# A change to a kernel

A Trainium2 kernel in raw Bass. Each change is traced through the code before it is run; then its result is given, and at the end why.

## The inputs

From the reference program:

~~~python
D_MODEL = 1024
BATCH = 1
SEQ = 1024
DEPTH = 2
DEC_BATCH = 8
DEC_SEQ = 16
PAST_LEN = 512
CHUNK = 64
META = 16
N_A_LAYERS = DEPTH // 2
N_B_LAYERS = DEPTH - N_A_LAYERS
A_HEADS = 4
A_DQK = D_MODEL // (2 * A_HEADS)
A_DV = D_MODEL // A_HEADS
A_QK = A_HEADS * A_DQK
A_V = A_HEADS * A_DV
A_IN = 2 * A_QK + 2 * A_V + 2 * A_HEADS
B_HEAD_DIM = 64
B_Q_HEADS = D_MODEL // B_HEAD_DIM
B_KV_HEADS = 4
B_GROUP = B_Q_HEADS // B_KV_HEADS
WINDOW = 128
WINDOW_CHUNKS = WINDOW // CHUNK
ROPE_THETA = 10000.0
D_FF = -(-8 * D_MODEL // (3 * 256)) * 256
EPS = 1e-6
F_BIAS_LO = 3.0
F_BIAS_HI = 6.0
kernel_name = 'yoco_mlstm_swa_sink_stream_step'
_drawn_inputs = setup_inputs
def setup_inputs(seed: int = 0) -> dict:
    key = jax.random.key(seed)
    ks = jax.random.split(key, 32)
    nrm = lambda k, shape, s: jax.random.normal(k, shape, jnp.float32) * s
    gain = lambda k, shape: 1.0 + 0.02 * jax.random.normal(k, shape, jnp.float32)
    f_bias = jnp.linspace(F_BIAS_LO, F_BIAS_HI, A_HEADS, dtype=jnp.float32)[None, :]
    a_b_gate = jnp.concatenate([nrm(ks[20], (N_A_LAYERS, A_HEADS), 0.1),
                                f_bias + nrm(ks[21], (N_A_LAYERS, A_HEADS), 0.1)], axis=-1)
    return {
        'x_prompt': nrm(ks[0], (BATCH, SEQ, D_MODEL), 1.0),
        'x_sample': nrm(ks[1], (DEC_BATCH, DEC_SEQ, D_MODEL), 1.0),
        'state_c': nrm(ks[2], (DEC_BATCH, N_A_LAYERS, A_HEADS, A_DQK, A_DV), 0.1),
        'state_n': nrm(ks[3], (DEC_BATCH, N_A_LAYERS, A_HEADS, A_DQK), 0.5),
        'state_m': nrm(ks[4], (DEC_BATCH, N_A_LAYERS, A_HEADS), 0.5),
        'cache_meta_k': nrm(ks[5], (DEC_BATCH, META, B_KV_HEADS, B_HEAD_DIM), 1.0),
        'cache_meta_v': nrm(ks[6], (DEC_BATCH, META, B_KV_HEADS, B_HEAD_DIM), 1.0),
        'cache_win_k': nrm(ks[7], (DEC_BATCH, WINDOW, B_KV_HEADS, B_HEAD_DIM), 1.0),
        'cache_win_v': nrm(ks[8], (DEC_BATCH, WINDOW, B_KV_HEADS, B_HEAD_DIM), 1.0),
        'meta_tokens': nrm(ks[9], (META, D_MODEL), 1.0),
        'norm_mix': gain(ks[10], (DEPTH, D_MODEL)),
        'norm_ffn': gain(ks[11], (DEPTH, D_MODEL)),
        'w_gate_up': nrm(ks[12], (DEPTH, D_MODEL, 2 * D_FF), D_MODEL ** -0.5),
        'w_down': nrm(ks[13], (DEPTH, D_FF, D_MODEL), D_FF ** -0.5),
        'a_w_in': nrm(ks[14], (N_A_LAYERS, D_MODEL, A_IN), D_MODEL ** -0.5),
        'a_b_gate': a_b_gate,
        'a_g_head': gain(ks[15], (N_A_LAYERS, A_V)),
        'a_w_out': nrm(ks[16], (N_A_LAYERS, A_V, D_MODEL), A_V ** -0.5),
        'g_kv': gain(ks[17], (D_MODEL,)),
        'w_kv': nrm(ks[18], (D_MODEL, 2 * B_KV_HEADS * B_HEAD_DIM), D_MODEL ** -0.5),
        'b_w_q': nrm(ks[19], (N_B_LAYERS, D_MODEL, B_Q_HEADS * B_HEAD_DIM), D_MODEL ** -0.5),
        'b_sinks': nrm(ks[22], (N_B_LAYERS, B_Q_HEADS), 0.5),
        'b_w_o': nrm(ks[23], (N_B_LAYERS, B_Q_HEADS * B_HEAD_DIM, D_MODEL), (B_Q_HEADS * B_HEAD_DIM) ** -0.5),
        'g_final': gain(ks[24], (D_MODEL,)),
    }
def setup_inputs(seed=0):
    import zlib
    import numpy as np
    out = dict(_drawn_inputs(seed))
    spreads = {}
    factors = {'norm_ffn': 3.058,
     'a_g_head': 4.907,
     'g_kv': 8.095,
     'b_sinks': 25.877,
     'g_final': 8.077,
     'cache_meta_k': 8.0,
     'cache_meta_v': 8.0}
    for name, (base, spread) in spreads.items():
        noise = np.random.default_rng([zlib.crc32(name.encode()), seed]).standard_normal(out[name].shape)
        drawn = base * np.exp(spread * noise) if base else spread * noise
        out[name] = __import__('jax').numpy.asarray(drawn.astype(out[name].dtype))
    for name, factor in factors.items():
        out[name] = (out[name] * factor).astype(out[name].dtype)
    return out
~~~

## The kernel

This version passes the check below. Parts that the changes do not touch are left out, as marked.

~~~python
from contextlib import ExitStack
import numpy as np
import concourse.bass as bass
from concourse import mybir
from concourse.alu_op_type import AluOpType as ALU
F32 = mybir.dt.float32
F32R = mybir.dt.float32r
ACT = mybir.ActivationFunctionType
AX_X = mybir.AxisListType.X
ds = bass.ds
P = 128
D = 1024
KD = D // P
META, SEQ, NB, TS = 16, 1024, 8, 16
NS = NB * TS
T = META + SEQ + NS
T_S = META + SEQ
TOK_ALL = [(0, 400), (400, 384), (784, 384)]
TOK_REAL = [(META + 384 * c, 384) for c in range(3)]
HA, DQK, DV = 4, 128, 256
# ... lines 21 to 23 left out
CHUNK, WINDOW, PAST = 64, 128, 512
EPS = 1e-6
SCORE_SCALE = HD ** -0.5
MCH = 128
# ... lines 28 to 41 left out
def _build(nc, a, ctx, upto):
# ... lines 43 to 47 left out
        return nc.alloc_sbuf_tensor_at(name, shape, dt, offset=offset), offset + (n + 31) // 32 * 32
    def sb(name, shape, dt=F32):
        t, base[0] = at(name, shape, dt, base[0])
        return t
# ... lines 52 to 79 left out
    psum = ctx.enter_context(nc.psum_tensor("psum", [P, 8, 512], F32))
# ... lines 81 to 85 left out
    S = dict(locals())
# ... lines 87 to 89 left out
class Ffn:
    def __init__(self, nc, a, s, name, layer, gain, parity, base, early, tok, before=None):
# ... lines 92 to 116 left out
        self.after = {x: self.z[x] + n for x, n in counts.items()}
# ... lines 118 to 144 left out
    def weight_hi(self, act, p):
        r = self.raw_of(p)
        act.wait_ge(self.w_loaded[r], self.z["w_loaded"][r] + 16 * (p // 2 + 1))
        act.activation(self.s["wh"][:, self.slot(p), :], self.s["raw"][:, r, :], ACT.Copy).then_inc(self.w_hi, 1)
# ... lines 149 to 165 left out
    def x_split(self, act, c):
        s = self.s
        t0, nt = self.tok[c]
        for k in range(KD):
            act.activation(s["xh"][:, k, t0:t0 + nt], s["h"][:, k, t0:t0 + nt], ACT.Copy,
                           scale=s["gains"][:, self.gain, k:k + 1]).then_inc(self.x_hi, 1)
    def squares(self, act, c):
        t0, nt = self.tok[c]
# ... lines 174 to 179 left out
    def sums(self, eng, c):
        t0, nt = self.tok[c]
        acc = self.acc[:, t0:t0 + nt]
        for k in range(1, KD):
# ... lines 184 to 187 left out
            eng.tensor_tensor(acc, acc, self.sq[:, n % 2, 0:nt], ALU.add).then_inc(self.x_sum, 1)
    def x_low(self, dve, c, k):
        s = self.s
        t0, nt = self.tok[c]
        dve.wait_ge(self.x_hi, self.z["x_hi"] + 8 * c + k + 1)
        dve.scalar_tensor_tensor(s["xl"][:, k, t0:t0 + nt], s["h"][:, k, t0:t0 + nt], s["gains"][:, self.gain, k:k + 1],
                                 s["xh"][:, k, t0:t0 + nt].bitcast(F32), ALU.mult, ALU.subtract).then_inc(self.x_lo, 1)
    def scalar(self, act, x_free, h_ready):
        s, tok = self.s, self.tok
        h, xh, gains, psum = s["h"], s["xh"], s["gains"], s["psum"]
# ... lines 198 to 263 left out
        psum, xh, xl, wh, wl, weight_tile = s["psum"], s["xh"], s["xl"], s["wh"], s["wl"], s["weight_tile"]
# ... lines 265 to 271 left out
        def gate_up(p, c, bank, entering=False):
# ... lines 273 to 360 left out
    def vector(self, dve, after=None):
        s, tok = self.s, self.tok
        h, xh, xl, gains, psum, rstd = s["h"], s["xh"], s["xl"], s["gains"], s["psum"], s["rstd"]
# ... lines 364 to 377 left out
        def product(n2, c, evac):
# ... lines 379 to 382 left out
            dve.tensor_tensor(x, x, self.gate[:, n2 % 2, t0:t0 + nt], ALU.mult).then_inc(self.hid, 1)
# ... lines 384 to 434 left out
class Mid:
# ... lines 436 to 439 left out
        self.psum, self.ident, self.gains, self.rstd = (s[x] for x in ("psum", "ident", "gains", "rstd"))
# ... lines 441 to 450 left out
        self.last = [max(g for g, x in enumerate(self.groups) if x[0] == p) for p in range(self.NP_W)]
# ... lines 452 to 463 left out
        self.st, place = at("mid_stats", [P, 2, 8, 4], F32, place)
# ... lines 465 to 479 left out
        self.rows = (row0, row1, row2)
# ... lines 481 to 492 left out
        self.after = {x: n if x == "w_loaded" else n + counts.get(x, 0) for x, n in self.z.items()}
# ... lines 494 to 529 left out
        t0 = (T_S if dec else META) + CHUNK * (d if dec else i)
# ... lines 531 to 584 left out
    def weight_scale(self, pool, p):
        pool.wait_ge(self.w_loaded[self.raw_of(p)], self.z["w_loaded"][self.raw_of(p)] + self.loads_before(p))
        v = self.raw[:, self.raw_of(p), :].rearrange("p (k n) -> p k n", k=KD)
        pool.tensor_tensor(v, v, self.gains[:, 3 if p % 6 < 2 else 4, :].unsqueeze(2).to_broadcast([P, KD, P]),
                           ALU.mult).then_inc(self.w_scaled, 1)
    def weight_hi(self, act, p):
# ... lines 591 to 604 left out
        act.activation(self.wh[:, self.wslot[p], :], self.raw[:, self.raw_of(p), :], ACT.Copy).then_inc(self.w_hi, 1)
# ... lines 606 to 611 left out
    def sync(self, sp):
# ... lines 613 to 619 left out
        with nc.allow_non_contiguous_dma("sinks"):
            for j in range(2):
                sp.dma_start(self.sink[CHUNK * j:CHUNK * j + CHUNK, 0, :], sinks[0:1, j, :].to_broadcast([CHUNK, 8]))\
                    .then_inc(self.first_ld, 16)
                for b in range(4):
                    q = 2 * TS * b + TS * j
                    sp.dma_start(self.sinkd[q:q + TS, 0, :], sinks[0:1, j, :].to_broadcast([TS, 8])).then_inc(self.first_ld, 16)
# ... lines 627 to 637 left out
        def store_rows(pair, x, items):
# ... lines 639 to 641 left out
            for j in items:
                sp.wait_ge(self.rowc, k + j + 1)
                if j == 0:
                    sp.dma_start(a[m][0].rearrange("t h d -> t (h d)")[:, cols], self.rows[0][0:META, :])\
                        .then_inc(self.row_st[0], 16)
                    if x == 1:
                        sp.wait_ge(self.x_sum, self.z["x_sum"] + 22)
                        for mp in range(2):
                            for hf in range(2):
                                q = CHUNK * mp + 32 * hf
                                sp.dma_start(self.vm[q:q + META, pair, HD * hf:HD * hf + HD],
                                             self.rows[0][0:META, HD * hf:HD * hf + HD]).then_inc(self.vml, 16)
# ... lines 654 to 656 left out
                else:
                    for b in range(NB):
                        sp.dma_start(a[d][b, WINDOW - TS:WINDOW].rearrange("t h d -> t (h d)")[:, cols],
                                     self.rows[2][TS * b:TS * b + TS, :]).then_inc(self.row_st[2], 16)
# ... lines 661 to 710 left out
    def gpsimd(self, pool):
        def sums(c):
            t0, nt = TOK_ALL[c]
            acc = self.acc[:, t0:t0 + nt]
            for k in range(1, KD):
# ... lines 716 to 719 left out
                pool.tensor_tensor(acc, acc, self.sq[:, n % 2, 0:nt], ALU.add).then_inc(self.x_sum, 1)
# ... lines 721 to 779 left out
    def scalar(self, act):
        f = self.f
        psum, flat = self.psum, self.flat
        def x_split(c):
            t0, nt = TOK_ALL[c]
            act.wait_ge(f.dn_evac, 24 * (f.passes - 1) + 8 * (c + 1))
            for k in range(KD):
                act.activation(self.xh[:, k, t0:t0 + nt], self.h[:, k, t0:t0 + nt], ACT.Copy).then_inc(self.x_hi, 1)
# ... lines 788 to 811 left out
        def step_hi(z):
# ... lines 813 to 815 left out
            act.activation(self.xh[:, 4:8, t0:t0 + CHUNK], self.ogt[:, z % 2], ACT.Copy).then_inc(self.shi, 1)
        def meta_v_rden(z):
# ... lines 818 to 826 left out
            act.activation(self.rb[:], flat[:, RD:RD + 2 * P], ACT.Copy).then_inc(self.pmc, 1)
# ... lines 828 to 841 left out
        def chunk_hi(c):
            t0, nt = TOK_REAL[c]
            act.wait_ge(self.og_ld[c], 16)
            act.activation(self.xh[:, 0:4, t0:t0 + nt], self.xl[:, 0:4, t0:t0 + nt].bitcast(F32), ACT.Copy).then_inc(self.chi, 1)
# ... lines 846 to 886 left out
    def bank(self, g):
        return g if g < 6 else g % 3
    def tensor(self, pe):
        f = self.f
        psum, flat, ident = self.psum, self.flat, self.ident
# ... lines 892 to 1009 left out
        def values(z):
# ... lines 1011 to 1023 left out
            else:
# ... lines 1025 to 1029 left out
                for mp in range(2):
                    rows = slice(CHUNK * mp, CHUNK * mp + CHUNK)
# ... lines 1032 to 1056 left out
        t0, nt = TOK_ALL[c]
# ... lines 1058 to 1069 left out
    def vector(self, dve):
        psum, flat = self.psum, self.flat
        def tables(c):
# ... lines 1073 to 1078 left out
            for x in (self.cosr, self.sinr):
                dve.tensor_tensor(x[:, t0:t0 + nt], x[:, t0:t0 + nt], r, ALU.mult).then_inc(self.rst, 1)
        def leave(g):
            dve.wait_ge(self.done, g + 1)
            if g >= self.NPROJ:
# ... lines 1084 to 1086 left out
                dve.tensor_tensor(x, x, psum[:, self.bank(g), 0:nt], ALU.add).then_inc(self.evac, 1)
# ... lines 1088 to 1095 left out
            if n % 6 == 1:
                dst = self.kv[:, 1, t0:t0 + nt] if n == 1 else self.stg[:, t0:t0 + nt]
                dve.tensor_tensor(dst, psum[:, self.bank(g), 0:nt], self.rstd[:, t0:t0 + nt], ALU.mult).then_inc(self.evac, 1)
            else:
                dve.tensor_tensor(self.stg[:, t0:t0 + nt], psum[:, self.bank(g), 0:nt], self.cosr[:, t0:t0 + nt], ALU.mult).then_inc(self.rope, 1)
        def leave_rope(g):
# ... lines 1102 to 1107 left out
            dve.tensor_tensor(self.swp[:, 0:nt], self.swp[:, 0:nt], self.sinr[:, t0:t0 + nt], ALU.mult).then_inc(self.rope, 1)
            dve.wait_ge(self.rope, 2 * k)
            x = self.stg[:, t0:t0 + nt]
            if n < 2 or n >= 6:
                dst = self.kv[:, 0, t0:t0 + nt] if n == 0 else x
                dve.tensor_tensor(dst, x, self.swp[:, 0:nt], ALU.add).then_inc(self.evac, 1)
# ... lines 1114 to 1124 left out
        def place_rows(pair, x, items):
            k = 3 * (2 * pair + x)
            for j in items:
# ... lines 1128 to 1134 left out
                dve.tensor_copy(self.rows[j][0:n, :], flat[0:n, o:o + P]).then_inc(self.rowc, 1)
# ... lines 1136 to 1169 left out
        def maxima(z):
# ... lines 1171 to 1173 left out
            pairs = lambda x: x.rearrange("p (hf mp) -> p mp hf", mp=2)
# ... lines 1175 to 1181 left out
            dve.scalar_tensor_tensor(units(st[:, u, 1, :]), units(st[:, u, 0, :]), -SCORE_SCALE,
                                     pairs(sink[:, 1, 4 * pair:4 * pair + 4]), ALU.mult, ALU.min).then_inc(self.neg, 1)
            dve.wait_ge(self.neg, z + 1)
            dve.tensor_tensor(units(st[:, u, 4, :]), pairs(sink[:, 0, 4 * pair:4 * pair + 4]), units(st[:, u, 1, :]), ALU.add)\
                .then_inc(self.dsk, 1)
        def denominators(z):
# ... lines 1188 to 1190 left out
            dve.tensor_tensor(self.st[:, u, 6, :], self.st[:, u, 3, :], self.st[:, u, 5, :], ALU.add).then_inc(self.den, 1)
# ... lines 1192 to 1198 left out
        for g in range(self.NG):
# ... lines 1200 to 1214 left out
            if g == 6:
                dve.wait_ge(self.first_ld, 16 * 12)
                dve.tensor_scalar(self.sink[:, 1, :], self.sink[:, 0, :], -1.0, None, ALU.mult).then_inc(self.rst, 1)
                dve.tensor_scalar(self.sinkd[:, 1, :], self.sinkd[:, 0, :], -1.0, None, ALU.mult).then_inc(self.rst, 1)
# ... lines 1219 to 1230 left out
def front(nc, a, s):
    at, sem, psum, ident, ones, h = s["at"], s["sem"], s["psum"], s["ident"], s["ones"], s["h"]
# ... lines 1233 to 1236 left out
    E1 = DV + 1
    place = [s["x_end"]]
    def sb(name, shape, dt=F32):
        t, place[0] = at("fr_" + name, shape, dt, place[0])
        return t
    CW = 400
    tmp = sb("tmp", [P, 4, CW])
    dgt, _ = at("fr_diag", [P, 4, P], F32, place[0])
    grow, _ = at("fr_small_rows", [6 * KD + NB * HA, P], F32, place[0] + 4 * P * 4)
    hnc = sb("hn_loaded", [P, 2, CW])
    n_in, n_out, n_rows = sb("n_in", [P, NB, HA]), sb("n_out", [P, NB * HA + HA]), sb("n_rows", [NB * HA + HA, P])
    col = sb("cols", [P, 10, 2, HA])
    ssx = sb("sums_x", [P, 10])
    small = sb("small", [P, 2, 8])
    bg = sb("gate_bias", [HA, 2])
    sm = sb("state_m", [HA, NB])
    shared = place[0]
    exb = sb("exp", [P, 2, T])
    sib = sb("state_scale", [P, 2, T])
    qkv = sb("qkv", [P, 2, 4, MCH])
    CS = sb("decode_state", [P, NB, E1])
    C = sb("state", [P, 2, E1])
    va = sb("v_ones", [P, 2, E1])
    kw = sb("k_weighted", [P, 2, MCH])
    pr = sb("weights", [P, 2, MCH])
    qs = sb("q_scaled", [P, 2, MCH])
# ... lines 1263 to 1270 stand in the diff
    place[0] = shared + 2 * T * 4
    bb, mm, t1, keep, nm = (sb(x, [HA, T]) for x in ("cumulated", "stabiliser", "t1", "keep", "neg_m"))
    rows = sb("rows", [36, T])
# ... lines 1274 to 1281 left out
    for hd in range(HA):
# ... lines 1283 to 1287 left out
    last_group = [max(g for g, (n, c) in enumerate(groups) if n == t) for t in range(NT)]
    first_group = [min(g for g, (n, c) in enumerate(groups) if n == t) for t in range(NT)]
    S0, HG = 18, 12
    O0, OUT0 = first_group[17], first_group[25]
# ... lines 1292 to 1300 stand in the diff
        return None, None
    def stores_on(t, upto):
        return sum(1 for g in range(upto + 1) if g % 4 == t and tiles[groups[g][0]][0] in ("q", "k", "v", "o")
# ... lines 1304 to 1322 left out
    ktd, vsd, numd, updd, backd = (sem("fr_pe_" + x) for x in ("k_turned", "v_scores", "num", "update", "h_turned"))
    kwd, ssq, hsd = (sem("fr_act_" + x) for x in ("k_weighted", "squares", "h_turned"))
    vad, prd, qsd, aden, den, rden, msd, facd, hnd, cup = (sem("fr_dve_" + x) for x in (
# ... lines 1326 to 1330 left out
    kwmd, csp, csu = sem("fr_act_seq_k"), sem("fr_pe_seq_update"), sem("fr_dve_seq_state")
    cs_ld, cs_st, c_st = sem("fr_states_loaded"), sem("fr_states_stored"), sem("fr_c_stored")
# ... lines 1333 to 1344 left out
    CH = list(TOK_ALL)
    XT = [("meta", 0, META)] + [("prompt", META + P * i, P) for i in range(8)] + [("sample", T_S, P)]
# ... lines 1347 to 1349 left out
    with nc.Block() as block:
        @block.sync
        def _(sp):
            def load_x(i):
                kind, t0, n = XT[i]
                src = {"meta": a["meta_tokens"], "sample": a["x_sample"].rearrange("b t d -> (b t) d")}.get(kind)
                if src is None:
# ... lines 1357 to 1371 left out
            def store_tmp(g):
# ... lines 1373 to 1379 left out
                elif kind == "o" and n - 17 < SPILL:
# ... lines 1381 to 1396 left out
            def load_rows(hd):
                u = hd % 2
                if hd >= 2:
                    sp.wait_ge(csu, NB * (hd - 1))
# ... lines 1401 to 1404 left out
                sp.dma_start(sib[:, u, :], row_d[1, hd].rearrange("(x t) -> x t", x=1).to_broadcast([P, T]))\
                    .then_inc(si_ld[u], 16)
            def load_qkv(e):
# ... lines 1408 to 1415 left out
                sp.dma_start(qkv[:, e % 2, :, 0:n], qkv_d[hd, :, :, t0:t0 + n].rearrange("j p t -> p j t"))\
                    .then_inc(qkv_ld[e % 2], 16)
            def load_states(hd):
                if hd:
                    sp.wait_ge(cs_st, 16 * hd)
                sp.dma_start(CS[:, :, 0:DV], a["state_c"][:, 0, hd].rearrange("b d e -> d b e")).then_inc(cs_ld, 16)
            def store_states(hd):
                sp.wait_ge(csu, NB * (hd + 1))
                sp.dma_start(a["c_s"][:, 0, hd].rearrange("b d e -> d b e"), CS[:, :, 0:DV]).then_inc(cs_st, 16)
            def store_c(hd):
                sp.wait_ge(cup, 9 * (hd + 1))
                sp.dma_start(a["c_p"][0, 0, hd], C[:, hd % 2, 0:DV]).then_inc(c_st, 16)
# ... lines 1428 to 1443 left out
            for w, c in (("win_k_s", "cache_win_k"), ("win_v_s", "cache_win_v")):
                sp.dma_start(a[w][:, 0:WINDOW - TS], a[c][:, TS:WINDOW]).then_inc(wcopy, 16)
            for g in range(NG + 1):
# ... lines 1447 to 1459 left out
                if g == 12:
                    sp.wait_ge(rd, 5)
                    with nc.allow_non_contiguous_dma("small"):
                        sp.dma_start(a["m_p"].rearrange("b a h -> h (a b)"), mm[:, T_S - 1:T_S]).then_inc(m_out, 16)
                        sp.dma_start(a["m_s"].rearrange("b a h -> h (a b)"), mm[:, T_S + TS - 1:T:TS]).then_inc(m_out, 16)
# ... lines 1465 to 1478 left out
                if st is not None:
# ... lines 1480 to 1491 left out
                        store_hn(10 * hd + 9)
                        store_states(hd)
                    if st == 3 and hd:
# ... lines 1495 to 1501 stand in the diff
                if g == O0 + 3 * SPILL + 3:
                    for t in range(4):
                        sp.wait_ge(tst[t], 16 * stores_on(t, O0 + 3 * SPILL - 1))
# ... lines 1505 to 1507 left out
                    sp.wait_ge(c_st, 16 * HA)
# ... lines 1509 to 1520 left out
        def _(act):
            for n, g in enumerate((a["norm_mix"][0], a["a_g_head"][0], a["norm_ffn"][0], a["g_kv"],
# ... lines 1523 to 1528 left out
            def w_split(n):
# ... lines 1530 to 1532 left out
                act.activation(wh[:, slot_of(n), :], raw[:, n % 2, :], ACT.Copy).then_inc(w_hi, 1)
            def x_squares(c):
                act.wait_ge(x_in[c], 16 * len(CHUNK_X[c]))
                for i in CHUNK_X[c]:
# ... lines 1537 to 1539 left out
                    act.activation(psum[0:n, NBK[0]:NBK[1] + 1, :].rearrange("p b c -> p (b c)"), xin[0:n, i, :], ACT.Square,
                                   accum_out=ssx[0:n, i:i + 1]).then_inc(sqd, 1)
            def x_split(c, src, gain, base):
                t0, nt = CH[c]
                for k in range(KD):
                    act.activation(xh[:, k, t0:t0 + nt], src[:, k, t0:t0 + nt], ACT.Copy,
                                   scale=1.0 if gain is None else gains[:, gain, k:k + 1]).then_inc(xhi, 1)
            def x_root(c):
                t0, nt = CH[c]
                act.wait_ge(tot, CHUNK_X[c][-1] + 1)
                act.activation(rstd[:, t0:t0 + nt], psum[:, UB, 0:nt], ACT.Sqrt, scale=1.0 / D,
                               bias=epsc[:, 0:1]).then_inc(root, 1)
            def exps(hd, lo, hi):
                u = hd % 2
                for st in range(lo, hi):
                    t0, n = STEPS[st]
                    act.activation(exb[0:n, u, t0:t0 + n], exb[0:n, u, t0:t0 + n], ACT.Exp,
                                   bias=col[0:n, st, 0, hd:hd + 1]).then_inc(exa, 1)
            def back(e):
# ... lines 1559 to 1565 left out
                act.activation(hs[:, e % 2, :, 0:n],
                               psum[:, KB, P:3 * P].rearrange("p (j t) -> p j t", j=2)[:, :, 0:n], ACT.Copy)\
                    .then_inc(hsd, 1)
            def squares(e):
# ... lines 1570 to 1574 left out
                act.activation(junk[0:n, :], psum[0:n, NBK[e % 2], 0:DV], ACT.Square, scale=small[0:n, e % 2, 2:3],
                               accum_out=small[0:n, e % 2, 3:4]).then_inc(ssq, 1)
            def weighted(e):
# ... lines 1578 to 1580 left out
                act.wait_ge(exm, 4 * hd + (1 if st == 0 else 2 if st < 5 else 3))
                if e >= 2:
                    act.wait_ge(updd, e - 1)
                last = t0 + n - 1
# ... lines 1585 to 1596 stand in the diff
            act.wait_ge(gnd, 2)
            act.wait_ge(placed, 8)
            x_split(0, h, 0, 0)
            w_split(1)
# ... lines 1601 to 1612 left out
            act.activation(t1[:], t1[:], ACT.Exp, scale=-1.0).then_inc(ra, 1)
# ... lines 1614 to 1619 left out
            act.activation(rows[32:32 + HA, :], mm[:], ACT.Exp, scale=-1.0).then_inc(ra, 1)
            w_split(5)
            for g in range(15, NG + 1):
# ... lines 1623 to 1627 left out
                if st is not None:
# ... lines 1629 to 1631 left out
                    if st >= 2:
                        back(e - 2)
                    if st <= 8:
                        weighted(e)
# ... lines 1636 to 1645 stand in the diff
                            act.wait_ge(nm_ld[(hd + 1) % 2], 16 * ((hd + 1) // 2 + 1))
                        exps(hd + 1, 2 * (st - 3), 2 * (st - 3) + 2)
                for n in range(6, NT):
                    if g == first_group[n] - 2:
                        w_split(n)
                if g >= NG - 2 and g < NG:
                    act.wait_ge(done, last_group[NT - 3 + g - (NG - 2)] + 1)
                    f.weight_hi(act, g - (NG - 2))
                if O0 <= g - 1 < OUT0:
                    i = (g - 1) % 4
# ... lines 1656 to 1662 stand in the diff
                    c = g - (OUT0 - 2)
                    act.wait_ge(done, OUT0 - 2 + c)
                    if c == 0:
                        act.wait_ge(og_ld, 16 * SPILL)
# ... lines 1667 to 1672 left out
        def _(pool):
# ... lines 1674 to 1682 left out
            def w_split(n):
                pool.wait_ge(w_hi, n + 1)
                for half in range(2):
                    v = slice(512 * half, 512 * half + 512)
                    pool.tensor_tensor(wl[:, slot_of(n), v], raw[:, n % 2, v], wh[:, slot_of(n), v].bitcast(F32),
                                       ALU.subtract).then_inc(w_lo, 1)
            def masks(hd, part):
                u = hd % 2
                if part == 0:
                    pool.wait_ge(exa, 10 * hd + 1)
                    x = exb[0:META, u, 0:META]
                    pool.affine_select(out=x, in_=x, compare_op=ALU.is_ge, fill=0.0, base=0, pattern=[[1, META]],
                                       channel_multiplier=-1).then_inc(exm, 1)
                elif part < 3:
                    pool.wait_ge(exa, 10 * hd + 1 + 4 * part)
                    t0 = META + 4 * MCH * (part - 1)
                    x = exb[:, u, t0:t0 + 4 * MCH].rearrange("p (c t) -> p c t", t=MCH)
                    pool.affine_select(out=x, in_=x, compare_op=ALU.is_ge, fill=0.0, base=0,
                                       pattern=[[0, 4], [1, MCH]], channel_multiplier=-1).then_inc(exm, 1)
                else:
                    pool.wait_ge(exa, 10 * hd + 10)
                    x = exb[:, u, T_S:T]
# ... lines 1705 to 1707 left out
                    x = exb[:, u, T_S:T].rearrange("p (b t) -> p b t", t=TS)
                    pool.affine_select(out=x, in_=x, compare_op=ALU.is_ge, fill=0.0, base=0,
                                       pattern=[[-TS, NB], [0, TS]], channel_multiplier=1).then_inc(exm, 1)
# ... lines 1711 to 1719 left out
            pool.memset(keep[:, META:T_S:MCH], 0.0).then_inc(kept, 1)
            pool.memset(keep[:, T_S:T:TS], 0.0).then_inc(kept, 1)
            pool.memset(rows[:], 0.0).then_inc(kept, 1)
            w_split(4)
            w_split(5)
            for g in range(15, NG + 1):
                hd, st = ml(g)
                if g == 17:
# ... lines 1728 to 1731 left out
                    pool.memset(qm[:], 0.0).then_inc(qmz, 1)
                    pool.memset(va[:, :, DV:E1], 1.0).then_inc(vao, 1)
                    for part in range(4):
                        masks(0, part)
                if st is not None:
# ... lines 1737 to 1760 left out
        def _(pe):
            pe.wait_ge(const, 5)
            def turn_x(c):
                pe.wait_ge(x_in[c], 16 * len(CHUNK_X[c]))
                for i in CHUNK_X[c]:
                    n = XT[i][2]
                    for half in range(2):
# ... lines 1768 to 1770 left out
                        for k in range(4):
                            x = pe.transpose(psum[:, KB + u % 2, k * P:k * P + n],
                                             xin[0:n, i, (4 * half + k) * P:(4 * half + k + 1) * P], ident[0:n, 0:n])
                        x.then_inc(turned, 1)
            def totals(c):
# ... lines 1776 to 1778 left out
                for i in CHUNK_X[c]:
                    n = XT[i][2]
                    pe.wait_ge(dgd, i + 1)
                    pe.matmul(psum[:, UB, t:t + n], ones[0:n, :], dgt[0:n, i - CHUNK_X[c][0], 0:n], start=True, stop=True)\
                        .then_inc(tot, 1)
                    t += n
            def group(g):
# ... lines 1786 to 1792 left out
                for k in range(KD):
                    if n == 0:
                        pe.wait_ge(xlo, 8 * c + k + 1)
                    elif n == 25 and k % 3 == 0:
                        pe.wait_ge(xlp, 3 * c + k // 3 + 1)
                    elif n == 25:
                        pe.wait_ge(xlo, 24 + 5 * c + k - k // 3)
                    for m, (w, x) in enumerate(((hi, xh), (hi, xl), (lo, xh))):
# ... lines 1801 to 1803 left out
            def back(e):
                st = e % 10
                n = STEPS[st][1]
# ... lines 1807 to 1812 stand in the diff
                    x = pe.transpose(psum[:, KB, P + j * P:P + j * P + n], hn[0:n, e % 2, j * P:(j + 1) * P], ident[0:n, 0:n])
                x.then_inc(backd, 1)
            def front_part(e):
# ... lines 1816 to 1820 left out
                    pe.wait_ge(kwd, e)
                if e and st == 0:
                    pe.wait_ge(hsd, e)
# ... lines 1824 to 1829 stand in the diff
                    .then_inc(vsd, 1)
            def values(e):
                hd, st = e // 10, e % 10
                n = STEPS[st][1]
                u = e % 2
                num = psum[0:n, NBK[u], 0:E1]
                pe.wait_ge(prd, e + 1)
# ... lines 1837 to 1871 stand in the diff
            group(0)
            totals(0)
            group(1)
# ... lines 1875 to 1882 left out
            for g in range(6, NG):
                hd, st = ml(g)
                if g == 17:
                    pe.wait_ge(ra, 4)
                    pe.wait_ge(rd, 9)
                    for i, (t0, n) in enumerate(STEPS):
                        x = pe.transpose(psum[0:n, KB, i * 36:i * 36 + 36], rows[:, t0:t0 + n], ident[0:36, 0:36])
                    x.then_inc(rows_pe, 1)
                if st is not None:
                    e = 10 * hd + st
                    if st >= 2:
                        back(e - 2)
                    if st <= 9:
# ... lines 1896 to 1908 stand in the diff
        @block.vector
        def _(dve):
            def place_x(c):
                for i in CHUNK_X[c]:
                    kind, t0, n = XT[i]
                    for half in range(2):
                        u = 2 * i + half
                        dve.wait_ge(turned, u + 1)
                        dve.tensor_copy(h[:, 4 * half:4 * half + 4, t0:t0 + n],
                                        psum[:, KB + u % 2, :].rearrange("p (k t) -> p k t", k=4)[:, :, 0:n])\
                            .then_inc(placed, 1)
            def diag(c):
                for i in CHUNK_X[c]:
# ... lines 1922 to 1925 left out
                    dve.tensor_scalar(dgt[0:n, i - CHUNK_X[c][0], 0:n], ident[0:n, 0:n], ssx[0:n, i:i + 1], None, ALU.mult)\
                        .then_inc(dgd, 1)
            def x_low(c, src, gain, base):
                t0, nt = CH[c]
                for k in range(KD):
                    if gain is None and k % 3 == 0:
# ... lines 1932 to 1934 left out
                    if gain is None:
                        dve.tensor_tensor(xl[:, k, t0:t0 + nt], x, hi, ALU.subtract).then_inc(xlo, 1)
                    else:
                        dve.scalar_tensor_tensor(xl[:, k, t0:t0 + nt], x, gains[:, gain, k:k + 1], hi, ALU.mult,
# ... lines 1939 to 1944 left out
            def leave(g):
# ... lines 1946 to 1950 left out
                if kind == "gate":
                    for half, dst in enumerate((gi, gf)):
                        x = dve.tensor_tensor(dst[:, t0:t0 + nt], psum[32 * half:32 * half + HA, g % DB, 0:nt],
                                              rstd[0:HA, t0:t0 + nt], ALU.mult)
                    x.then_inc(freed, 1)
                elif kind == "out":
                    dve.tensor_tensor(h[:, j, t0:t0 + nt], h[:, j, t0:t0 + nt], o, ALU.add).then_inc(freed, 1)
                else:
# ... lines 1959 to 1962 left out
                    if kind == "q":
                        dve.scalar_tensor_tensor(tmp[:, g % 4, 0:nt], o, QSCALE, rstd[:, t0:t0 + nt], ALU.mult, ALU.mult)\
                            .then_inc(freed, 1)
                    else:
                        dve.tensor_tensor(tmp[:, g % 4, 0:nt], o, rstd[:, t0:t0 + nt], ALU.mult).then_inc(freed, 1)
            def gated(g):
# ... lines 1969 to 1974 left out
                if j >= SPILL:
                    dst = og[:, j, t0:t0 + nt]
                    if k == 3 * SPILL:
# ... lines 1978 to 1980 left out
                        dve.wait_ge(c_st, 16 * HA)
                dve.scalar_tensor_tensor(dst, tmp[:, g % 4, 0:nt], gains[:, 1, j:j + 1], hnc[:, k % 2, 0:nt],
                                         ALU.mult, ALU.mult).then_inc(ogs, 1)
            def row_step(i):
                if i == 0:
                    dve.wait_ge(smalls, 32)
                    dve.wait_ge(freed, 7)
                    dve.tensor_scalar(gf[:], gf[:], bg[:, 1:2], None, ALU.add).then_inc(aden, 1)
                    dve.tensor_scalar(gi[:], gi[:], bg[:, 0:1], None, ALU.add).then_inc(aden, 1)
                    dve.wait_ge(aden, 1)
                    dve.scalar_tensor_tensor(t1[:], gf[:], -1.0, gf[:], ALU.mult, ALU.max).then_inc(rd, 1)
                elif i == 1:
# ... lines 1993 to 1998 left out
                    dve.tensor_tensor_scan(bb[:], keep[:], gf[:], 0.0, ALU.mult, ALU.add).then_inc(rd, 1)
                elif i == 2:
                    dve.tensor_tensor_scan(mm[:, 0:T_S], gf[:, 0:T_S], gi[:, 0:T_S], 0.0, ALU.add, ALU.max).then_inc(rd, 1)
                    for b in range(NB):
                        w = slice(T_S + b * TS, T_S + (b + 1) * TS)
                        x = dve.tensor_tensor_scan(mm[:, w], gf[:, w], gi[:, w], sm[:, b:b + 1], ALU.add, ALU.max)
                    x.then_inc(rd, 1)
                elif i == 3:
# ... lines 2007 to 2011 left out
                    dve.tensor_tensor(v(t1[:, META:T_S], MCH), v(nm[:, META:T_S], MCH),
                                      mm[:, META - 1:T_S - 1:MCH].unsqueeze(2).to_broadcast([HA, NMC, MCH]), ALU.add)\
                        .then_inc(rd, 1)
                    dve.tensor_tensor(v(t1[:, T_S:T], TS), v(nm[:, T_S:T], TS),
                                      sm[:].unsqueeze(2).to_broadcast([HA, NB, TS]), ALU.add).then_inc(rd, 1)
                else:
                    dve.tensor_tensor(rows[0:HA, :], gi[:], bb[:], ALU.subtract).then_inc(rd, 1)
            def ab(e):
# ... lines 2020 to 2023 left out
                if e >= 2:
                    dve.wait_ge(updd, e - 1)
                else:
                    dve.wait_ge(vao, 1)
                dve.tensor_copy(va[0:n, u, 0:DV], psum[0:n, VB, 0:DV]).then_inc(vad, 1)
                dve.wait_ge(exm, 4 * hd + (1 if st == 0 else 2 if st < 5 else 3 if st < 9 else 4))
                dve.tensor_tensor(pr[0:n, u, 0:n], psum[0:n, VB, 2 * P:2 * P + n], exb[0:n, hd % 2, t0:t0 + n], ALU.mult)\
                    .then_inc(prd, 1)
                if st == 0:
                    dve.wait_ge(si_ld[hd % 2], 16 * (hd // 2 + 1))
                if st < 9:
                    dve.tensor_tensor(qs[:, u, 0:n], qkv[:, u, 0, 0:n], sib[:, hd % 2, t0:t0 + n], ALU.mult).then_inc(qsd, 1)
# ... lines 2036 to 2044 stand in the diff
                u = e % 2
                dve.wait_ge(ssq, e + 1)
                dve.tensor_scalar(small[0:n, u, 4:5], small[0:n, u, 3:4], 1.0 / DV, EPS, ALU.mult, ALU.add).then_inc(msd, 1)
            def normal(e):
# ... lines 2049 to 2051 left out
                dve.tensor_tensor(small[0:n, u, 6:7], small[0:n, u, 5:6], small[0:n, u, 2:3], ALU.mult).then_inc(facd, 1)
# ... lines 2053 to 2055 left out
                dve.tensor_scalar(hn[0:n, u, :], psum[0:n, NBK[u], 0:DV], small[0:n, u, 6:7], None, ALU.mult)\
                    .then_inc(hnd, 1)
            def dens(e):
# ... lines 2059 to 2061 left out
                x = psum[0:n, NBK[u], DV:E1]
                dve.wait_ge(numd, e + 1)
                dve.tensor_scalar(small[0:n, u, 1:2], x, -1.0, col[0:n, st, 1, hd:hd + 1], ALU.mult, ALU.max)\
                    .then_inc(aden, 1)
                dve.wait_ge(aden, e + 4)
                dve.tensor_tensor(small[0:n, u, 1:2], x, small[0:n, u, 1:2], ALU.max).then_inc(den, 1)
                dve.wait_ge(den, e + 1)
                dve.reciprocal(small[0:n, u, 2:3], small[0:n, u, 1:2]).then_inc(rden, 1)
            def state(e):
# ... lines 2071 to 2094 stand in the diff
            place_x(0)
            diag(0)
            dve.wait_ge(gnd, 2)
            x_low(0, h, 0, 0)
# ... lines 2099 to 2124 left out
            for g in range(13, NG + 1):
# ... lines 2126 to 2131 left out
                if g == 17:
                    dve.wait_ge(rows_pe, 1)
                    v = psum[:, KB, 0:360].rearrange("p (c x) -> p c x", x=36)
# ... lines 2135 to 2138 left out
                if st is not None:
                    e = 10 * hd + st
                    if st <= 9:
                        ab(e)
                    if 1 <= st <= 10:
                        means(e - 1)
# ... lines 2145 to 2154 stand in the diff
                        dve.tensor_copy(n_out[:, NB * HA + hd:NB * HA + hd + 1], C[:, hd % 2, DV:E1]).then_inc(nco, 1)
                if OUT0 - 2 <= g <= OUT0:
                    c = g - (OUT0 - 2)
                    x_low(c, og, None, 24 + 8 * c)
# ... lines 2159 to 2161 left out
def final(nc, a, s):
    at, sem, psum, ident, ones, h = s["at"], s["sem"], s["psum"], s["ident"], s["ones"], s["h"]
# ... lines 2164 to 2171 left out
    with nc.Block() as block:
# ... lines 2173 to 2208 left out
        def _(dve):
            dve.wait_ge(gl, 16)
            def mean_square(i):
                dve.wait_ge(sqr, 2 * i + 2)
                dve.tensor_tensor(ss[:, i, 2:3], ss[:, i, 0:1], ss[:, i, 1:2], ALU.add).then_inc(tot, 1)
                dve.wait_ge(tot, i + 1)
                dve.tensor_scalar(ss[:, i, 3:4], ss[:, i, 2:3], 1.0 / D, EPS, ALU.mult, ALU.add).then_inc(root, 1)
            mean_square(0)
            for i in range(NT):
# ... lines 2218 to 2222 left out
                for half in range(2):
                    w = slice(512 * half, 512 * half + 512)
                    dve.scalar_tensor_tensor(y[:, i % 3, w], psum[:, (2 * i + half) % 8, :], ss[:, i, 4:5], gf[:, w],
                                             ALU.mult, ALU.mult).then_inc(ev, 1)
OUTS = [("y_p", (1, SEQ, D)), ("y_s", (NB, TS, D)),
# ... lines 2228 to 2232 left out
def rotary_tables():
    pos = np.concatenate([np.arange(T_S), np.tile(META + PAST + np.arange(TS), NB)]).astype(np.float32)
# ... lines 2235 to 2256 left out
~~~

## The check

Each version is built for the chip and then run in the instruction-level simulator with its race detector on. The run must end, and the outputs must be finite and agree with the reference within bounds. A version can fail by a data race, a semaphore race, a deadlock, NaN or inf, wrong values, a read of memory that it has not written, or a refusal by the build. The simulator fills memory that was never written with NaN and refuses most reads of bytes that still belong to an earlier tile.

## Change 1, to the kernel above

~~~diff
--- before.py
+++ after.py
@@ -1263,8 +1263,8 @@
     hn = sb("hn", [P, 2, DV])
     junk = sb("junk", [P, DV])
     hs = sb("hn_turned", [P, 2, 2, MCH])
-    kwm = sb("seq_k_weighted", [P, 4, MCH])
-    qm = sb("q_masked", [P, NB, MCH])
+    kwm = sb("seq_k_weighted", [P, 2, MCH])
+    qm = sb("q_masked", [P, NB, 2 * TS])
     xin, e = at("fr_xin", [P, 10, D], F32, shared)
     place[0] = e
     gi, gf = sb("logi", [HA, T]), sb("logf", [HA, T])
@@ -1292,9 +1292,14 @@
     SPILL = 5
     DB = 3
     KB, VB, NBK, UB = 3, 4, (5, 6), 7
+    WAVES = ((0, 2, 4), (6, 1, 3), (5, 7))
+    SEQ_AT = {b: i for i, b in enumerate(b for wave in WAVES for b in wave)}
+    WAVE_BANK = (UB, NBK[0], VB)
     STEPS = [(0, META)] + [(META + MCH * c, MCH) for c in range(NMC)] + [(T_S, NS)]
     def slot_of(n):
         return n % 3
+    def seq_rows(b):
+        return slice(2 * TS * (b // 2), 2 * TS * (b // 2) + 2 * TS)
     def ml(g):
         if S0 <= g < S0 + HG * HA:
             return (g - S0) // HG, (g - S0) % HG
@@ -1495,7 +1500,7 @@
                         load_states(hd)
                 if O0 <= g < OUT0:
                     load_hn(g)
-                if g == S0 + HG * HA + 1:
+                if g == S0 + HG * HA + 2:
                     sp.wait_ge(nrd, 1)
                     sp.dma_start(a["n_s"].rearrange("b a h d -> (b a h) d"), n_rows[0:NB * HA, :]).then_inc(n_st, 16)
                     sp.dma_start(a["n_p"].rearrange("b a h d -> (b a h) d"), n_rows[NB * HA:NB * HA + HA, :]).then_inc(n_st, 16)
@@ -1585,12 +1590,10 @@
                 act.activation(kw[0:n, e % 2, :], psum[0:n, KB, 0:P], ACT.Copy, scale=exb[0:n, hd % 2, last:last + 1])\
                     .then_inc(kwd, 1)
             def seq_weighted(hd, b):
-                i = NB * hd + b
-                if i >= 4:
-                    act.wait_ge(csp, i - 3)
+                rows = seq_rows(b)
                 last = T_S + TS * b + TS - 1
-                x = act.activation(kwm[:, i % 4, :], psum[:, KB, 0:P], ACT.Copy, scale=exb[:, hd % 2, last:last + 1])
-                x.then_inc(kwmd, 1)
+                act.activation(kwm[rows, b % 2, :], psum[rows, KB, 0:P], ACT.Copy, scale=exb[rows, hd % 2, last:last + 1])\
+                    .then_inc(kwmd, 1)
             w_split(0)
             x_squares(0)
             act.wait_ge(const, 5)
@@ -1636,10 +1639,12 @@
                     if st == 9:
                         act.wait_ge(ktd, e + 1)
                         act.wait_ge(exm, 4 * hd + 4)
-                        for b in range(NB):
+                        if hd:
+                            act.wait_ge(csp, NB * hd)
+                        for b in SEQ_AT:
                             seq_weighted(hd, b)
                     if st == 10:
-                        act.wait_ge(csp, NB * (hd + 1))
+                        act.wait_ge(kwmd, NB * (hd + 1))
                         act.sem_inc(kwd, 1)
                     if hd + 1 < HA and 3 <= st <= 7:
                         if st == 3:
@@ -1656,7 +1661,7 @@
                     nt = CH[groups[g - 1][1]][1]
                     act.wait_ge(freed, g)
                     act.activation(tmp[:, i, 0:nt], tmp[:, i, 0:nt], ACT.Sigmoid).then_inc(sig, 1)
-                if g == S0 + HG * HA:
+                if g == S0 + HG * HA + 1:
                     act.wait_ge(ntd, 1)
                     act.activation(n_rows[:], psum[0:NB * HA + HA, KB, 0:P], ACT.Copy).then_inc(nrd, 1)
                 if OUT0 - 2 <= g <= OUT0:
@@ -1807,6 +1812,8 @@
                 pe.wait_ge(hnd, e + 1)
                 if st <= 7:
                     pe.wait_ge(kwd, e + 2)
+                elif st == 8:
+                    pe.wait_ge(kwmd, NB * (e // 10 + 1))
                 if e:
                     pe.wait_ge(hsd, e)
                 for j in range(2):
@@ -1824,6 +1831,8 @@
                 pe.transpose(psum[0:n, KB, 0:P], qkv[:, u, 1, 0:n], ident[:]).then_inc(ktd, 1)
                 if e:
                     pe.wait_ge(prd, e)
+                if e and st == 0:
+                    pe.wait_ge(csu, e // 10 * NB - 2)
                 for j in range(2):
                     pe.transpose(psum[0:n, VB, j * P:(j + 1) * P], qkv[:, u, 2 + j, 0:n], ident[:])
                 pe.matmul(psum[0:n, VB, 2 * P:2 * P + n], qkv[:, u, 1, 0:n], qkv[:, u, 0, 0:n], start=True, stop=True)\
@@ -1837,35 +1846,34 @@
                 pe.wait_ge(qsd, e + 1)
                 if e >= 2:
                     pe.wait_ge(hnd, e - 1)
+                if hd and st == 0:
+                    pe.wait_ge(csu, NB * hd)
+                    pe.sem_inc(updd, 1)
                 if 1 <= st <= 8:
                     pe.wait_ge(cup, 9 * hd + st)
                     pe.matmul(num, qs[:, u, 0:n], C[:, hd % 2, :], start=True, stop=False)
                 elif st == 9:
                     pe.wait_ge(cs_ld, 16 * (hd + 1))
                     pe.wait_ge(ncd, hd + 1)
-                    for b in range(NB):
-                        pe.matmul(num, qm[:, b, :], CS[:, b, :], start=(b == 0), stop=False)
+                    for par in range(2):
+                        for b in range(par, NB, 2):
+                            pe.matmul(psum[seq_rows(b), NBK[u], 0:E1], qm[:, b, :], CS[:, b, :], start=(par == 0), stop=False)
                 pe.matmul(num, pr[0:n, u, 0:n], va[0:n, u, :], start=(st == 0), stop=True).then_inc(numd, 1)
                 if st < 9:
                     pe.wait_ge(kwd, e + 1)
-                    if hd and st == 0:
-                        pe.wait_ge(csu, NB * hd)
-                    elif st:
+                    if st:
                         pe.wait_ge(cup, 9 * hd + st)
                     pe.matmul(psum[:, UB, 0:E1], kw[0:n, u, :], va[0:n, u, :], start=True, stop=True).then_inc(updd, 1)
+            def seq_updates(hd, wave):
+                if wave == 0:
+                    pe.wait_ge(cup, 9 * hd + 9)
+                    pe.wait_ge(hnd, 10 * hd + 9)
                 else:
-                    pe.wait_ge(cup, 9 * hd + 9)
-                    pe.wait_ge(hnd, e)
-                    for b in range(NB):
-                        i = NB * hd + b
-                        pe.wait_ge(kwmd, i + 1)
-                        if b >= 2:
-                            pe.wait_ge(csu, i - 1)
-                        x = pe.matmul(psum[:, UB if b % 2 == 0 else NBK[1 - u], 0:E1], kwm[:, i % 4, :], va[:, u, :],
-                                      start=True, stop=True)
-                        x.then_inc(csp, 1)
-                    pe.wait_ge(csu, NB * (hd + 1))
-                    pe.sem_inc(updd, 1)
+                    pe.wait_ge(csu, NB * hd + 3 * wave)
+                for b, bank in zip(WAVES[wave], WAVE_BANK):
+                    rows = seq_rows(b)
+                    pe.wait_ge(kwmd, NB * hd + SEQ_AT[b] + 1)
+                    pe.matmul(psum[:, bank, 0:E1], kwm[rows, b % 2, :], va[rows, 1, :], start=True, stop=True).then_inc(csp, 1)
             pe.wait_ge(gl, 112)
             pe.transpose(psum[:, UB, 0:6 * KD + NB * HA], grow[:], ident[0:6 * KD + NB * HA, 0:6 * KD + NB * HA]).then_inc(grt, 1)
             turn_x(0)
@@ -1896,13 +1904,15 @@
                         if e == 0:
                             pe.wait_ge(cols_ev, 1)
                         front_part(e)
-                if g == S0 + HG * HA:
+                if g == S0 + HG * HA + 1:
                     pe.wait_ge(nco, HA)
                     pe.wait_ge(hsd, 10 * HA)
                     pe.transpose(psum[0:NB * HA + HA, KB, 0:P], n_out[:], ident[:]).then_inc(ntd, 1)
                 group(g)
                 if st is not None and st <= 9:
                     values(10 * hd + st)
+                if st is not None and st >= 9:
+                    seq_updates(hd, st - 9)
             f.tensor(pe, lambda pe, q: pe.wait_ge(freed, min(NG - 2 + q, NG)))
             m.tensor(pe)
             f1.tensor(pe, m.bank_free)
@@ -2036,9 +2046,9 @@
                 else:
                     dve.wait_ge(qmz, 1)
                     x = qm[:]
-                    diag_blocks = bass.AP(x.tensor, x.offset, [list(x.ap[0]), [MCH + TS, NB], [1, TS]])
-                    dve.tensor_tensor(diag_blocks, qkv[:, u, 0, :].rearrange("p (b t) -> p b t", t=TS),
-                                      sib[:, hd % 2, t0:t0 + n].rearrange("p (b t) -> p b t", t=TS), ALU.mult)\
+                    diag_blocks = bass.AP(x.tensor, x.offset, [list(x.ap[0]), [4 * TS, NB // 2], [3 * TS, 2], [1, TS]])
+                    pairs = lambda y: y.rearrange("p (j b t) -> p j b t", b=2, t=TS)
+                    dve.tensor_tensor(diag_blocks, pairs(qkv[:, u, 0, :]), pairs(sib[:, hd % 2, t0:t0 + n]), ALU.mult)\
                         .then_inc(qsd, 1)
             def means(e):
                 n = STEPS[e % 10][1]
@@ -2071,24 +2081,21 @@
                 hd, st = e // 10, e % 10
                 t0, n = STEPS[st]
                 v = hd % 2
-                if st < 9:
-                    dve.wait_ge(updd, e + 1)
-                    if st == 0:
-                        if hd >= 2:
-                            dve.wait_ge(c_st, 16 * (hd - 1))
-                        dve.tensor_copy(C[:, v, :], psum[:, UB, 0:E1]).then_inc(cup, 1)
-                    else:
-                        last = t0 + n - 1
-                        dve.scalar_tensor_tensor(C[:, v, :], C[:, v, :], sib[:, v, last:last + 1], psum[:, UB, 0:E1],
-                                                 ALU.mult, ALU.add).then_inc(cup, 1)
+                dve.wait_ge(updd, e + 1)
+                if st == 0:
+                    if hd >= 2:
+                        dve.wait_ge(c_st, 16 * (hd - 1))
+                    dve.tensor_copy(C[:, v, :], psum[:, UB, 0:E1]).then_inc(cup, 1)
                 else:
-                    for b in range(NB):
-                        i = NB * hd + b
-                        dve.wait_ge(csp, i + 1)
-                        last = T_S + TS * b + TS - 1
-                        dve.scalar_tensor_tensor(CS[:, b, :], CS[:, b, :], sib[:, v, last:last + 1],
-                                                 psum[:, UB if b % 2 == 0 else NBK[1 - e % 2], 0:E1], ALU.mult, ALU.add)\
-                            .then_inc(csu, 1)
+                    last = t0 + n - 1
+                    dve.scalar_tensor_tensor(C[:, v, :], C[:, v, :], sib[:, v, last:last + 1], psum[:, UB, 0:E1],
+                                             ALU.mult, ALU.add).then_inc(cup, 1)
+            def seq_states(hd, wave):
+                for b, bank in zip(WAVES[wave], WAVE_BANK):
+                    dve.wait_ge(csp, NB * hd + SEQ_AT[b] + 1)
+                    last = T_S + TS * b + TS - 1
+                    dve.scalar_tensor_tensor(CS[:, b, :], CS[:, b, :], sib[:, hd % 2, last:last + 1], psum[:, bank, 0:E1],
+                                             ALU.mult, ALU.add).then_inc(csu, 1)
             dve.wait_ge(grt, 1)
             dve.tensor_copy(gains[:].rearrange("p n k -> p (n k)"), psum[:, UB, 0:6 * KD]).then_inc(gnd, 1)
             dve.tensor_copy(n_in[:].rearrange("p b h -> p (b h)"), psum[:, UB, 6 * KD:6 * KD + NB * HA]).then_inc(gnd, 1)
@@ -2145,10 +2152,13 @@
                         normal(e - 1)
                     if st <= 9:
                         dens(e)
+                    if st < 9:
                         state(e)
+                    else:
+                        seq_states(hd, st - 9)
                     if st == 8:
                         dve.tensor_copy(CS[:, :, DV], n_in[:, :, hd]).then_inc(ncd, 1)
-                    if st == 10:
+                    if st == 11:
                         dve.wait_ge(csu, NB * (hd + 1))
                         dve.wait_ge(cup, 9 * (hd + 1))
                         dve.tensor_copy(n_out[:, hd:NB * HA:HA], CS[:, :, DV])
~~~

### Trace

1. Hunks in order.
- `kwm` goes from [P,4,128] to [P,2,128], and `qm` from [P,8,128] to [P,8,32].
- `WAVES`, `SEQ_AT`, `WAVE_BANK` = (7, 5, 4) and `seq_rows` are new.
- sync: the `n_rows` store moves one group later.
- act: `seq_weighted` works on 32 rows with slot `b % 2` and no per-item `csp` wait. The caller waits `csp >= 8*hd` and uses `SEQ_AT` order. At st 10 `kwd` is bumped after `kwmd`. The `n_rows` copy is one group later.
- PE: `back` gains a `kwmd` wait at st 8, and `front_part` gains a `csu` wait. `values` uses column tiles for `num` at st 9 and bumps `updd` at the next head. `seq_updates` runs at st 9, 10 and 11. The turn of `n_out` is one group later.
- DVE: the `diag_blocks` pattern changes, `state` is split into `state` and `seq_states`, and the `n_out` copies move to st 11.

2. Layout. Relative to `shared`: `exb` 0, `sib` 9344, `qkv` 18688, `CS` 22784, `C` 31008, `va` 33088, `kw` 35168, `pr` 36192, `qs` 37216, `hn` 38240, `junk` 40288, `hs` 41312, `kwm` 43360 to 44384, `qm` 44384 to 45408. `gi` lies at 40960 to 45632 and `gf` at 45632 to 50304. Does `qm` now meet an unguarded reader? The old `qm` (45408 to 49504) also shared 224 bytes with `gi`, whose last reader is the `rows` subtraction. The memset at g == 17 follows waits in left-out lines. Any wait that protected that overlap covers this reader, which touches all of `gi` in one instruction. `va`'s memset in the same block also overlays `rows`. Both buffers only shrink, so space is no issue.

3. `diag_blocks`: b = 2j+p starts at 64j + 48p = 32b + 16p. For b=0 that is 0; b=1: 48 (block 32, second half); b=7: 192+48 = 240 = 224+16. The end is 256, inside the buffer. The inputs split as j=4, b=2, t=16, in the same order. There are three free dims per operand, which fits the three 3-D patterns of `tensor_tensor`, the partition being separate. The other halves stay zero from `pool.memset(qm[:], 0.0)`, behind `qmz`.

4. `num` at st 9, e=9, bank 6. par=0 runs b=0,2,4,6 into partitions 0, 32, 64, 96 with start=True. par=1 runs b=1,3,5,7 on the same quadrants with start=False. Does a start clear another group's bits? The Trainium skill's PSUM page puts the zero region at bank × written quadrants, so each start clears only its own quadrant. The final 128-row `pr` matmul has start=False and accumulates onto set bits everywhere. Columns of M=32 at 0/32/64/96 are legal column tiles. Row 16p+t of block j receives q of sequence 2j+p against `CS[:, b]`, as needed.

5. `kwm`: pairs (b//2, b%2) are distinct for the eight b, so no byte is written twice per head. Column `last` of `exb` is masked block-diagonal (`exm >= 4*hd + 4`), so the neighbour's 16 rows become zero and a K=32 contraction gives the same update. Across heads, hd=1 writes after `csp >= 8`, when all reads by PE are complete.

6. Waves. `SEQ_AT` is 0:0, 2:1, 4:2, 6:3, 1:4, 3:5, 5:6, 7:7. Wave 0 uses rows 0, 32, 64 into banks 7, 5, 4; wave 1 rows 96, 0, 32 into 7, 5, 4; wave 2 rows 64, 96 into 7, 5. Could different row tiles write one bank together? Within a wave the banks differ. Between waves `csu >= 8*hd + 3` or `+ 6` means DVE has emptied all three. Both operands share rows, so they have the same legal row tile. Waits on `kwmd` are 1..8 in the order in which act issues.

7. First use of the banks at hd=0. Bank 7: `cup >= 9`, so `state(8)` has read it. Bank 5 holds `num` of e=8: `hnd >= 9` means `normal(8)` finished, after `squares(8)`. Bank 4: `values(9)` waited `prd >= 10`, the later of DVE's two reads. Bank 6, still read for e=9, is untouched by the waves.

8. Next head, e=10. `front_part` writes bank 4 after `csu >= 8-2 = 6`; its last wave use is index 5, evacuated at `csu` = 6. Banks 5 and 7 are written in `values(10)` only after `csu >= 8`. These close.

9. Bank 3. PE's `back(8)` at st 10 would write while act reads rows of KB; `pe.wait_ge(kwmd, NB * (e // 10 + 1))` closes it. `back(9)` at st 11 follows it on PE. `front_part(10)` waits `kwd >= 10`, whose tenth increment follows `kwmd >= 8`. Is that `sem_inc` ordered behind `weighted(8)`? act waited `ktd >= 10`, and PE issued that transpose after `kwd >= 9`, so it is.

10. `updd`: nine per head, the tenth by `pe.sem_inc` in `values(10)` after `csu >= 8`. `ab(10)` and `weighted(10)` need 9, which exists. `ab(11)` overwrites `va` slot 1 after 10, so all wave reads are done. `state(10)` needs 11, given by the matmul. After head 3 the total is 39 instead of 40; no printed line waits for 40, and left-out waits cannot be judged.

11. Deadlock question. PE at st 9 waits `hnd >= 9` from DVE's `normal(8)`, which precedes `dens(9)`. DVE wave 0 then waits `csp` 1..3. PE wave 1 at st 10 waits `csu` 3, given at DVE st 9; wave 2 waits 6, given at st 10. `normal(9)` on DVE at st 10 needs e=9 data. `store_states` waits `csu >= 8*(hd+1)` on sync beside `store_hn(10*hd+9)`, whose data is turned back at st 11; the exact step is unprinted. No cycle shows.

12. `seq_states` writes `CS[:, b]` after `csp`, whose matmul follows `values(9)`'s reads of `CS`; matmuls complete in order. `n_out` at st 11 waits `csu >= 8*(hd+1)`, already issued in that step. For hd=3 that is g=65; PE turns it at g=67, act copies at 67 and sync stores at 68, with `hsd >= 40` clearing bank 3.

13. Weighing. Nothing in the printed lines breaks. The riskiest access is the row-tiled update into banks 7, 5 and 4, closed by `pe.wait_ge(csu, NB * hd + 3 * wave)`, plus `csu >= 8*hd - 2` for bank 4. Residual risk lies in left-out waits on `updd` and sync's step order. The forecast is a pass.

Verdict before the run: it passes the check (chance of passing: 86 in 100).

### Result

The version passed the check. It also gave the right result on a Trainium2 chip.

## Why change 1 passed

A near version failed with a data race:

~~~text
PsumBankConflict: PSUM bank conflict (core 0): PE WRITE(psum) and the earlier Activation READ(psum) both use PSUM bank 3, partitions 0-31, and nothing orders them: the earlier instruction is Activation instruction #111 and engine PE is only synchronized with Activation instructions through #109.
Prior Instruction I-1450 : ACT Activation out=[dt.float32@fr_seq_k_weighted_85_set+128:[[256, 32], [1, 128]]] in=[dt.float32@psum_set+1536:[[4096, 32], [1, 128]], 0, dt.float32@fr_exp_73_set+1071:[[2336, 32], [1, 1]], 0] func=ActivationFunctionType.Copy  update:S[fr_act_seq_k]++1
[cut]
~~~

From that version to this one:

~~~diff
--- before.py
+++ after.py
@@ -1813,4 +1813,6 @@
                 if st <= 7:
                     pe.wait_ge(kwd, e + 2)
+                elif st == 8:
+                    pe.wait_ge(kwmd, NB * (e // 10 + 1))
                 if e:
                     pe.wait_ge(hsd, e)
~~~

The place most easily broken is PSUM bank 3 (`KB`) at step 10 of a head. Activation reads it in eight pieces, `psum[rows, KB, 0:P]`, one `kwmd` increment each. PE's `back(8)` transposes `hn` into columns P to 3P of that same bank. Other columns give no safety: the Trainium skill's PSUM page keeps engines apart by bank × quadrant, and the message reports such a pair.

Before `back(8)`, PE has issued only wave 0 of `seq_updates`, whose highest wait is `kwmd` 3 (b = 0, 2, 4). The old condition `if st <= 7` gives `back(8)` no wait on Activation's copies, and `hsd` counts earlier turns.

The near version's message fits. Its output is `fr_seq_k_weighted` +128, slot 1, and `exp` column 1071 = 1040 + 16 + 15. So b = 1, the fifth copy, is Activation #111, and #109 is the third, b = 4. The PE instruction is not named; `back(8)` of head 0 is likely, since the differing lines guard exactly it.

`pe.wait_ge(kwmd, NB * (e // 10 + 1))` asks for 8 at e = 8, so all eight reads are complete. `back(9)` comes later on PE behind the same wait. `front_part(10)` needs `kwd` 10, whose tenth increment Activation gives after `kwmd` 8.

The trace in hindsight. Step 9 decided it: it names Activation's reads of bank 3, PE's `back(8)` and the line that orders them, which is what the near version's message confirms. Step 13 ranked the row-tiled waves as riskier; those also hold, through the `csu` counts of 3 and 6 recounted in step 6. Step 2 rested on left-out waits before the `qm` memset, and steps 10 and 11 left open unseen `updd` waits and the sync order. The pass settles these for the simulator, and the right result on the chip shows no harm there in that run.

To carry over. When one PSUM read is split into several counted reads and other PE work is interleaved with them, check that each later PE write to that bank and quadrant waits for the last read's count, whatever columns it writes.
